# A change to a kernel

A Trainium2 kernel in raw Bass. Each change is traced through the code before it is run; then its result is given, and at the end why.

## The inputs

From the reference program:

~~~python
D_MODEL = 1024
BATCH = 1
SEQ = 256
DEPTH = 1
HEAD_DIM = 64
FOX_HEADS = D_MODEL // 2 // HEAD_DIM
RWKV_HEADS = D_MODEL // 2 // HEAD_DIM
FOX_WIDTH = FOX_HEADS * HEAD_DIM
RWKV_WIDTH = RWKV_HEADS * HEAD_DIM
D_MIX = FOX_WIDTH + RWKV_WIDTH
Q_BLOCK = 128
RMS_EPS = 1e-6
LNX_EPS = 64e-5
DECAY_LORA = max(32, int(round(1.8 * D_MODEL ** 0.5 / 32)) * 32)
ICLR_LORA = max(32, int(round(1.8 * D_MODEL ** 0.5 / 32)) * 32)
GATE_LORA = max(32, int(round(0.6 * D_MODEL ** 0.8 / 32)) * 32)
FOX_SPLITS = [FOX_WIDTH, FOX_WIDTH, FOX_WIDTH, FOX_WIDTH, FOX_HEADS, FOX_HEADS, FOX_HEADS]
RWKV_SPLITS = [RWKV_WIDTH, RWKV_WIDTH, RWKV_WIDTH, DECAY_LORA, ICLR_LORA, GATE_LORA]
FOX_COLS = sum(FOX_SPLITS)
RWKV_COLS = sum(RWKV_SPLITS)
D_IN_PROJ = FOX_COLS + RWKV_COLS
FORGET_BIAS_MEAN = 3.0
N_EXPERTS = 64
N_GROUPS = 8
TOPK_GROUPS = 4
TOP_K = 6
D_EXPERT = 256
D_SHARED = 256
ROUTED_SCALE = 2.5
EXPERT_BLOCK = 256
GROUP_HEADS = 4
N_GROUPS_2 = 4
N_IN = sum(IN_SIZES)
def setup_inputs(seed=0):
    out = dict(first_inputs(seed))
    for name, value in second_inputs(seed + 1).items():
        if name != "x":
            out[name + "_2"] = value
    return out
def setup_inputs(seed=0):
    import zlib
    import numpy as np
    out = dict(_drawn_inputs(seed))
    spreads = {}
    factors = {'fox_qn_g': 3.002,
     'fox_kn_g': 3.23,
     'rw_decay_up': 12.095,
     'mlstm_norm_2': 3.22,
     'hgrn_norm_2': 3.206,
     'ffn_conv_b_2': 8.0,
     'fox_on_g': 3.223,
     'rw_lnx_g': 3.026,
     'rw_lnx_b': 5.112}
    for name, (base, spread) in spreads.items():
        noise = np.random.default_rng([zlib.crc32(name.encode()), seed]).standard_normal(out[name].shape)
        drawn = base * np.exp(spread * noise) if base else spread * noise
        out[name] = jnp.asarray(drawn.astype(out[name].dtype))
    for name, factor in factors.items():
        out[name] = (out[name] * factor).astype(out[name].dtype)
    return out
~~~

## The kernel

This version passes the check below. Parts that the changes do not touch are left out, as marked.

~~~python
import math
from contextlib import ExitStack
import concourse.bass as bass
import numpy as np
from concourse import mybir
F32 = mybir.dt.float32
I32 = mybir.dt.int32
F32R = mybir.dt.float32r
ALU = mybir.AluOpType
ACT = mybir.ActivationFunctionType
AX = mybir.AxisListType
P = 128
T = 2
D = 1024
KT = D // P
BANK = 512
# ... lines 17 to 109 left out
def build(nc, A, consts, out):
# ... lines 111 to 114 left out
    ctx = ExitStack()
    def sb(name, shape, stack=ctx):
        return stack.enter_context(nc.sbuf_tensor(name, shape, F32))
    def stack_i32(stack, name, shape):
        return stack.enter_context(nc.sbuf_tensor(name, shape, I32))
    def stack_r(stack, name, shape):
        return stack.enter_context(nc.sbuf_tensor(name, shape, F32R))
    def sem(name):
        return ctx.enter_context(nc.semaphore(name))
    with ctx:
        RING = 2
        def with_low(name, shape, stack=ctx, low_shape=None):
            with ExitStack() as first:
                whole = sb(name, shape, first)
            return whole, stack_r(stack, name + "_12", low_shape or shape)
        ring, w_low = with_low("ring", [P, RING, KT * BANK + BANK])
# ... lines 131 to 136 left out
        ones = sb("ones", [1, P])
# ... lines 138 to 149 left out
        ada_sums = ring[:, 0, 0:4 * D]
        late_slot = (ring[:, 1, 0:2 * D], ring[:, 1, 2 * D:4 * D])
        h_scale, h_shift, norm1_cols = small[:, 24:32], small[:, 32:40], small[:, 40:48]
        rw_stack = ExitStack()
# ... lines 154 to 160 left out
        side_stack = ExitStack()
        with ExitStack() as ada:
            ada_ring = sb("ada_ring", [P, ADA_RING, 4 * BANK], ada)
        AUG = HD + 2
        with ExitStack() as before_heads:
# ... lines 166 to 177 left out
        wkv_stack = ExitStack()
# ... lines 179 to 189 left out
        with ExitStack() as in_heads:
# ... lines 191 to 203 left out
        p2_stack = ExitStack()
# ... lines 205 to 211 left out
        par_stack = ExitStack()
        with ExitStack() as shared:
# ... lines 214 to 221 left out
        moe_stack = ExitStack()
# ... lines 223 to 239 left out
        router_w = in_spare(P, KT, EXPERTS)
        router_b = in_spare(P, EXPERTS)
        score = in_spare(P, T, EXPERTS)
        sel = in_spare(P, T, EXPERTS)
        rt = in_spare(P, 6, T, EXPERTS)
        wts = in_spare(P, T, EXPERTS)
        assert taken[0] <= 2 * D
        taken[0] = 4 * D
        maskT = in_spare(EXPERTS, T * P)
        rankT = in_spare(EXPERTS, T * P)
        wtsT = in_spare(EXPERTS, T * P)
        of_chunk = in_spare(EXPERTS, 2, NC)
        assert taken[0] <= 6 * D
        rc = sb("rc", [P, 16], moe_stack)
        place = sb("place", [P, T, NC], moe_stack)
        weight = sb("weight", [P, T, NC], moe_stack)
        expert_of = stack_i32(moe_stack, "expert_of", [1, NC])
        tail_i = stack_i32(moe_stack, "tail_i", [1, 1])
        def gate_up_of(a, k):
            return a.rearrange("p (g k n) -> p g k n", g=2, k=KT)[:, :, k, :]
        def by_row(a, n):
            return a.rearrange("p (j k) -> p j k", k=n)
        def by_chunk(a, n):
            return a.rearrange("p (k j) -> p j k", k=n)
        xn_high = gains2_12[:, 2:4, :]
        hg_first = spare[:, 4 * D:4 * D + 12 * P].rearrange("p (k s c) -> p k s c", k=KT // 2, s=3)
        hg_last = xT[:, 0:KT // 2, :].rearrange("p k (s c) -> p k s c", s=2)
        y_high = mod_12[:, SC, :]
        y_low = xT_low[:, KT // 2:KT, :].rearrange("p k c -> p (k c)")
        pick = mod_12[:, SH, 0:BANK].rearrange("p (t c) -> p t c", t=T)
        putT = mod_12[:, SH, BANK:D].rearrange("p (b t c) -> p b t c", b=2, t=T)
        slot_w = rc[:, 10:12]
        silu_g = silu_c[:, 4:8, :].rearrange("p (t b) c -> p t (b c)", t=T)
        act_e = tmp[:, 0:BANK].rearrange("p (t c) -> p t c", t=T)
        act_eT = tmp[:, BANK:D].rearrange("p (t k c) -> p t k c", t=T, k=D_E // P)
        put = silu_c[:, 0:4, :].rearrange("p (b t) c -> p b t c", b=2)
        moe_stack.close()
# ... lines 277 to 282 stand in the diff
        e_row = sb("e_row", [GH, 2, T * P], mix_stack)
        qT2 = sb("qT2", [P, 2, T * P], mix_stack)
        kT2 = sb("kT2", [P, 2, T * P], mix_stack)
        v_aug = sb("v_aug", [P, T, GH, HD + 1], mix_stack)
        sc2 = sb("sc2", [P, 2, 3 * P], mix_stack)
        pr2 = sb("pr2", [P, 2, 3 * P], mix_stack)
        wT2 = sb("wT2", [P, 2, 3 * P], mix_stack)
        hg = sb("hg", [P, 5, T, GW], mix_stack)
        LF, HQ, HK, QK, HS = range(5)
        ex2 = sb("ex2", [P, 2, T * GW], mix_stack)
        fT = sb("fT", [P, 2, T * P], mix_stack)
        at = mod[:, SH, :].rearrange("p (a i c) -> p a i c", a=2, i=4)
        atx = mod[:, SC, 0:BANK].rearrange("p (a i c) -> p a i c", a=2, i=2)
        mem = (silu_c[:, :, :].rearrange("p k c -> p (k c)"), mod[:, GT, :])
        ckT = silu_c[:, :, :].rearrange("p (h b) c -> p h (b c)", h=CH)
        cv = mod[:, GT, :].rearrange("p (t c) -> p t c", t=T)
        mix_stack.close()
        end_stack = ExitStack()
        hbuf = sb("hbuf", [P, T, D], end_stack)
        cqT = sb("cqT", [P, CH, T * P], end_stack)
        scx = sb("scx", [P, 2, T, 2 * P], end_stack)
        prx = sb("prx", [P, 2, T, 2 * P], end_stack)
        prxT = sb("prxT", [P, 2, 4 * P], end_stack)
        cs = sb("cs", [P, 6, T * CH], end_stack)
        end_stack.close()
        par_stack.close()
        ffn_stack = ExitStack()
        hbuf_f = xn
        gateT = sb("gateT", [P, 2, 2, 2 + T * P], ffn_stack)
        convT = silu_c[:, :, :].rearrange("p (b i c) x -> p b i (c x)", b=2, i=2)
        siluT = mod[:, GT, :].rearrange("p (b i c) -> p b i c", b=2, i=2)
        actT, act_low = with_low("actT", [P, FT_TILES, T * P], ffn_stack)
        w_high = stack_r(ffn_stack, "w_high", [P, RING, KT * BANK])
        act_high = stack_r(ffn_stack, "act_high", [P, FT_TILES, T * P])
        xT_high = mod_12[:, 0:2, :].rearrange("p a (k c) -> p (a k) c", c=T * P)
        ffn_stack.close()
        p2_stack.close()
        bank = [ctx.enter_context(nc.psum_tensor(f"bank{i}", [P, BANK], F32)) for i in range(8)]
        w_full = [sem(f"w_full{i}") for i in range(RING)]
        lin_mm = sem("lin_mm")
# ... lines 323 to 356 left out
        vec_chain = sem("vec_chain")
# ... lines 358 to 447 left out
        in_high_made = sem("in_high_made")
# ... lines 449 to 460 left out
        def job(kind, w, lo, n, kt=KT, bias=None):
            dst = lambda slot: ring[:, slot, 0:kt * n].rearrange("p (k n) -> p k n", k=kt)
            parts = [(dst, A[w].rearrange("(k p) n -> p k n", p=P)[:, :, lo:lo + n])]
            if bias is not None:
                parts.append((lambda slot: ring[0:1, slot, KT * BANK:KT * BANK + n],
# ... lines 466 to 476 left out
        IN2_SLOT = len(jobs) + 1
        job("in2", "w_in_2", N_IN2 * BANK, IN2 - N_IN2 * BANK, bias="b_in_2")
        for w in ("w_ck_2", "w_cv_2"):
            job("cross", w, 0, CW)
        for h in range(2):
            job("mix", "w_mix_out_2", h * BANK, BANK)
        job("cross", "w_cq_2", 0, CW)
        job("co", "w_co_2", 0, D, kt=CW // P)
        J_OUT = len(IN_JOBS)
        N_OUT = dict(co=4)
        ROW_OF = (gate1, mod[:, SH, :], mod[:, SC, :], mod[:, GT, :])
        N_ROWS = 2 * len(ROW_OF)
        outputs = {}
        for j, (kind, *_rest) in enumerate(jobs):
            for t in range(N_OUT.get(kind, T)):
                outputs[(j, t)] = len(outputs)
            if j == J_OUT - 1:
                for i in range(N_ROWS):
                    outputs[(("row", i), 0)] = len(outputs)
            if kind == "in2":
                for i in range(N_IN2):
                    for t in range(T):
                        outputs[(("in2", i), t)] = len(outputs)
        for i in range(FF_JOBS):
            outputs[(len(jobs) + i, 0)] = len(outputs)
        J_IN2 = J_OUT + 2
        N_LATE = 4
        N_P2 = len(GAINS) - N_LATE - 2 + len(ROWS) + 3 + 2 + 1 + len(CONST_2)
        J_CK, J_CV, J_MIX = (J_IN2 + 1 + i for i in range(3))
        J_CQ, J_CO = J_MIX + 2, J_MIX + 3
        J_FFN = J_CO + 1
        assert J_FFN == len(jobs)
        UNIT = KT * 256
        units = []
        for i in range(FF_JOBS):
            for part in range(2):
                lo = part * D_FF + i * 256
                units.append((KT, A["w_ffn_in_2"].rearrange("(k p) n -> p k n", p=P)[:, :, lo:lo + 256]))
        for i in range(0, FT_TILES, 2):
# ... lines 516 to 521 stand in the diff
        def of_unit(a, u, lo=0, n=UNIT):
            lo += u % 2 * UNIT
            return a[:, (J_FFN + u // 2) % RING, lo:lo + n]
        def lin_bank(o):
            return o % 2 + 2 * (o in [outputs[(J_OUT + 1, t)] for t in range(T)]
                                or o in [outputs[(("row", i), 0)] for i in range(N_ROWS)])
        def after(j, t=0):
            return outputs[(j, t)] + 1
        def last_of(j):
            return after(j, N_OUT.get(jobs[j][0], T) - 1)
        TP_H = 0
        TP_AUG = 5
        TP_LORA = TP_AUG + 8
        TP_PROB = TP_LORA + 2
        TP_TIL = TP_PROB + HEADS
        TP_Y = TP_TIL + 8
        SC_CUMF = 0
        SC_FOX = (1, 2, 3, 4, 8, 12, 13, 15)
        SC_LORA = (5, 9)
        SC_CUM = (14, 16, 17)
        SC_GRAM = 18
        SC_ROUTER = SC_GRAM + 21
        SC_ROUTE = SC_ROUTER + 1
        SC_G2 = SC_ROUTE + 4
        SC_ML = SC_G2 + 1
        SC_MOBA = SC_ML + 2 * GH
        SC_HG = SC_MOBA + GH
        SC_X = SC_HG + 3 * (LEVELS + 1)
        TP_H2 = TP_Y + 4
        TP_IN2 = TP_H2 + 4
        TP_MEM = TP_IN2 + 4
        TP_ML = TP_MEM + 4
        TP_MOBA = TP_ML + 4
        TP_P2 = TP_MOBA + 2
        TP_HG = TP_P2 + GH
        TP_Y2 = TP_HG + LEVELS + 1
        TP_XN = TP_Y2 + 4
# ... lines 559 to 568 left out
        def _(sp):
            def stream(first, last):
                for j in range(first, last):
                    if j >= RING:
                        if J_IN2 < j <= J_IN2 + RING:
                            sp.wait_ge(lin_mm, after(("in2", N_IN2 - 1), T - 1))
                        else:
                            sp.wait_ge(lin_mm, last_of(j - RING))
                    for dst, src in jobs[j][4]:
                        sp.dma_start(dst(j % RING), src).then_inc(w_full[j % RING], 16)
# ... lines 579 to 606 left out
            def experts_of_pair(parity, e, gu_free, dn_free):
                gu_free()
                for c in range(2):
                    gate_up(ring[:, c, 0:GU_W] if parity == 0 else gu_odd[:, c, :],
# ... lines 611 to 632 left out
            for u in range(2 * N_IN2):
# ... lines 634 to 642 left out
                sp.dma_start(of_half(ring, u).rearrange("p (k n) -> p k n", n=BANK),
                             w[:, u % 2 * KT // 2:(u % 2 + 1) * KT // 2, c]).then_inc(full, 16)
                if u % 2:
                    sp.dma_start(ring[0:1, (IN2_SLOT + u // 2) % RING, KT * BANK:KT * BANK + BANK],
                                 A["b_in_2"][c].rearrange("(a n) -> a n", a=1)).then_inc(full, 16)
            stream(J_IN2 + 1, len(jobs))
            for u, (k, src) in enumerate(units):
# ... lines 650 to 657 left out
                sp.dma_start(of_unit(ring, u).rearrange("p (k n) -> p k n", k=k), src).then_inc(unit_full[u % 4], 16)
# ... lines 659 to 662 left out
        def _(act):
            chain = [0]
            def link(ins):
                chain[0] += 1
                ins.then_inc(act_chain, 1)
                act.wait_ge(act_chain, chain[0])
# ... lines 669 to 681 left out
            def lin_copy(j, t, dst):
                act.wait_ge(lin_mm, after(j, t))
                act.activation(dst, bank[lin_bank(outputs[(j, t)])][:, 0:jobs[j][2]], ACT.Copy).then_inc(lin_evac, 1)
            def lin_copy_heads(j, i, dst):
                act.wait_ge(lin_mm, after(j, i))
                act.activation(dst[:, 2 * i:2 * i + 2, :],
                               bank[outputs[(j, i)] % 2][:, :].rearrange("p (h c) -> p h c", h=2), ACT.Copy)\
# ... lines 689 to 702 left out
            for j in range(RING):
# ... lines 704 to 774 left out
            def scale_late(n):
                for u in range(late_n[0], late_n[0] + n):
                    act.wait_ge(ada_full[1 + u % 2], 16 * (u // 2 + 2))
                    act.activation(late_slot[u % 2], late_slot[u % 2], ACT.Copy,
# ... lines 779 to 808 left out
            for t in range(T):
                if t:
                    for i in range(N_ROWS):
                        act.wait_ge(lin_mm, after(("row", i)))
                        act.activation(ROW_OF[i // 2][:, i % 2 * BANK:(i % 2 + 1) * BANK],
                                       bank[lin_bank(outputs[(("row", i), 0)])][:, :], ACT.Copy).then_inc(lin_evac, 1)
                act.wait_ge(u_mm, 3 * t + 1)
                act.activation(rhs_u[:, 0, :], bank[2][:, :], ACT.Copy).then_inc(u_evac, 1)
                act.wait_ge(u_mm, 3 * t + 2)
                act.activation(rhs_u[:, 1, :], bank[3][:, :], ACT.Copy).then_inc(u_evac, 1)
                act.wait_ge(u_mm, 3 * t + 3)
                act.activation(y_rw[:, t, :], bank[2][:, :], ACT.Copy).then_inc(u_evac, 1)
# ... lines 821 to 830 left out
            for t in range(T):
                act.activation(xn_high[:, t, :], xn[:, t, :], ACT.Copy).then_inc(xn_high_made, 1)
# ... lines 833 to 840 left out
            for t in range(T):
                act.wait_ge(actT_mm, t + 1)
                act.activation(act_eT[:, t, :, :], bank[6 + t][:, 0:D_E].rearrange("p (k c) -> p k c", c=P),
                               ACT.Copy).then_inc(actT_copied, 1)
            def gathered(step, dst):
                for h in range(2):
                    act.wait_ge(gather_mm, step * 2 + h + 1)
                    act.activation(dst[:, 2 * h:2 * h + 2, :, :],
                                   bank[6 + h][:, :].rearrange("p (k s c) -> p k s c", k=2, s=2), ACT.Copy)\
                        .then_inc(gather_copied, 1)
            def move_odd():
                act.activation(hg_first[:, :, 1, :], hg_first[:, :, 2, :], ACT.Copy).then_inc(odd_moved, 1)
# ... lines 853 to 859 left out
            with act.Fori(0, QUADS) as i:
                for parity in range(2):
# ... lines 862 to 871 left out
                    act.activation(act_eT[:, 0, :, :], bank[5][:, 0:D_E].rearrange("p (k c) -> p k c", c=P),
                                   ACT.Copy).then_inc(actT_copied, 1)
                    act.wait_ge(spread_mm, p + 3)
                    for h in range(2):
                        act.wait_ge(down_mm, p * 2 + 1 + h)
                        act.activation(y_high[:, h * BANK:(h + 1) * BANK], bank[6 + h][:, :], ACT.Copy)\
                            .then_inc(y_copied, 1)
            with act.Fori(0, tail) as j:
                act.wait_ge(gu_mm, j * 2 + (PAIRS + 4))
                act.activation(silu_g[:, 0, :], bank[4][:, 0:D_E], ACT.Silu).then_inc(gate_act, 1)
                for h, dst in enumerate((hg_first, hg_last)):
                    act.wait_ge(gather_mm, j * 2 + (2 * PAIRS + 5 + h))
                    act.activation(dst[:, :, 0, :], bank[6 + h][:, :].rearrange("p (k c) -> p k c", c=P), ACT.Copy)\
                        .then_inc(gather_copied, 1)
                act.wait_ge(actT_mm, j + (PAIRS + 3))
                act.activation(act_eT[:, 0, :, :], bank[5][:, 0:D_E].rearrange("p (k c) -> p k c", c=P),
                               ACT.Copy).then_inc(actT_copied, 1)
                act.wait_ge(spread_mm, j + (PAIRS + 3))
                for h in range(2):
                    act.wait_ge(down_mm, j * 2 + (2 * PAIRS + 1 + h))
                    act.activation(y_high[:, h * BANK:(h + 1) * BANK], bank[6 + h][:, :], ACT.Copy)\
                        .then_inc(y_copied, 1)
            act.sem_inc(experts_copied, 1)
            for i, name in enumerate(GAINS):
                if 2 <= i < len(GAINS) - N_LATE:
                    act.dma_start(gain_of(i), bcast(A[name])).then_inc(p2_loaded, 16)
            for i, name in enumerate(ROWS):
                act.dma_start(rows2[:, i, :], bcast(A[name])).then_inc(p2_loaded, 16)
            for i in range(3):
                act.dma_start(rows2[:, 3 + i, :], bcast(A["sconv_w_2"][i])).then_inc(p2_loaded, 16)
            act.dma_start(conv_w[:, :, :], A["ffn_conv_w_2"]).then_inc(p2_loaded, 16)
            act.dma_start(conv_b[:, :], A["ffn_conv_b_2"]).then_inc(p2_loaded, 16)
            act.wait_ge(rel_made, 1)
            act.dma_start(rel[0:BUCKETS, :], A["rel_bias_2"]).then_inc(p2_loaded, 16)
            for name in CONST_2:
                act.dma_start(cst[name][:, :], consts[name]).then_inc(p2_loaded, 16)
            squares([x[:, 1, :]], [xn[:, 1, :]])
            rstd(small[:, 18:20], small[:, 16:18])
            act.wait_ge(x2_ready, 1)
            for t in range(T):
                act.dma_start(mem[t], A["mem_2"][t * P:(t + 1) * P, :]).then_inc(mem_loaded, 16)
            for i in range(len(GAINS) - N_LATE, len(GAINS)):
                act.dma_start(gain_of(i), bcast(A[GAINS[i]])).then_inc(late_gains, 16)
            squares([x[:, 1, :]], [xn[:, 1, :]])
# ... lines 916 to 921 stand in the diff
            act.wait_ge(tp_evac, TP_IN2 + 4)
# ... lines 923 to 928 stand in the diff
                if i < N_IN2 - 1:
                    in_high(2 * i + 2)
                    in_high(2 * i + 3)
                if i == 0:
                    rstd(small[:, 18:20], small[:, 16:18])
                for t in range(T):
                    act.wait_ge(lin_mm, after(("in2", i), t))
                    act.activation(z2[:, t, i * BANK:(i + 1) * BANK], bank[lin_bank(outputs[(("in2", i), t)])][:, :],
                                   ACT.Copy).then_inc(lin_evac, 1)
                if i == M_F // BANK:
                    act.wait_ge(lin_evac, after(("in2", i), 1))
                    f = ms[:, 0, :].rearrange("p (t h) -> p t h", t=T)
                    link(act.activation(f, z2[:, :, M_F:M_F + GH], ACT.Abs))
                    link(act.activation(ms[:, 1, :], ms[:, 0, :], ACT.Exp, scale=-1.0))
                    act.activation(ms[:, 2, :], ms[:, 1, :], ACT.Ln, bias=1.0).then_inc(ml_ln, 1)
            act.wait_ge(hankel_made, 1)
            for h in range(GH):
                row = rel_row[h:h + 1, :]
                act.dma_start(hankel[:, h, :], bass.AP(row.tensor, row.offset, [list(row.ap[0]), [1, P], [1, 2 * P]]))\
                    .then_inc(rel_copied, 16)
            act.wait_ge(lin_evac, after(("in2", N_IN2 - 1), 1))
            act.activation(z2[:, :, M_O:M_O + GW], z2[:, :, M_O:M_O + GW], ACT.Sigmoid).then_inc(z2_act, 1)
            act.activation(hg[:, LF, :, :], z2[:, :, H_F:H_F + GW], ACT.Sigmoid)
            act.activation(hg[:, HQ, :, :], z2[:, :, H_Q:H_Q + GW], ACT.Silu)
            act.activation(z2[:, :, H_G:H_G + GW], z2[:, :, H_G:H_G + GW], ACT.Silu).then_inc(hg_act, 1)
            act.wait_ge(m_ready, 1)
            act.activation(ms[:, 8, :], ms[:, 7, :], ACT.Exp, scale=-1.0).then_inc(m_exp, 1)
            for h in range(GH):
                act.wait_ge(d_ready, h + 1)
                if h >= 2:
                    act.wait_ge(w_ready, h - 1)
                act.activation(pr2[:, h % 2, 0:2 * P], sc2[:, h % 2, 0:2 * P], ACT.Exp, bias=ms[:, 5, h:h + 1])
                act.activation(pr2[:, h % 2, 2 * P:3 * P], sc2[:, h % 2, 2 * P:3 * P], ACT.Exp,
                               bias=ms[:, 5, GH + h:GH + h + 1]).then_inc(w_exp, 1)
            act.wait_ge(den_ready, 1)
            act.activation(ms[:, 10, :], ms[:, 9, :], ACT.Abs).then_inc(m_exp, 1)
            for h in range(GH):
# ... lines 966 to 1012 left out
            for i in range(4):
                act.wait_ge(lin_mm, after(J_CO, i))
                act.activation(hbuf[:, i // 2, (i % 2) * BANK:(i % 2 + 1) * BANK],
                               bank[outputs[(J_CO, i)] % 2][:, :], ACT.Copy).then_inc(lin_evac, 1)
# ... lines 1017 to 1027 left out
            def split_high(u):
                act.wait_ge(unit_full[u % 4], 16 * (u // 4 + 1))
                for q in range(0, UNIT, PIECE):
                    act.activation(of_unit(w_high, u, q, PIECE), of_unit(ring, u, q, PIECE), ACT.Copy)\
                        .then_inc(high_made, 1)
            def act_split_high(i):
                act.wait_ge(act_ready, i + 1)
                act.activation(act_high[:, 2 * i:2 * i + 2, :], actT[:, 2 * i:2 * i + 2, :], ACT.Copy)\
# ... lines 1036 to 1038 left out
            act.activation(xT_high, xT[:, :, :], ACT.Copy).then_inc(x_high_made, 1)
            split_high(1)
            for i in range(FF_JOBS):
# ... lines 1042 to 1044 left out
                act.activation(gateT[:, i % 2, :, 2:2 + T * P],
                               bank[outputs[(J_FFN + i, 0)] % 2][:, :].rearrange("p (i c) -> p i c", i=2),
                               ACT.Copy).then_inc(lin_evac, 1)
# ... lines 1048 to 1058 left out
            for t in range(T):
                act.wait_ge(ffn_mm, 2 * t + 2)
                for h in range(2):
                    ins = act.activation(hbuf_f[:, t, h * BANK:(h + 1) * BANK], bank[2 + 2 * t + h][:, :], ACT.Copy)
# ... lines 1063 to 1067 left out
        def _(pe):
            full = [0] * RING
# ... lines 1070 to 1072 left out
            def dense_tile(j, t, lhs, tiles=T, bias=False, part=(0, 1), bank_free=False):
                kind, lo, n, kt, parts, _ = jobs[j]
                if t == 0 and part[0] == 0:
                    full[j % RING] += 16 * len(parts)
                    pe.wait_ge(w_full[j % RING], full[j % RING])
# ... lines 1078 to 1080 left out
                for k in range(kt * part[0] // part[1], kt * (part[0] + 1) // part[1]):
                    mm = pe.matmul(bank[lin_bank(o)][:, 0:n], lhs(k, t), ring[:, j % RING, k * n:(k + 1) * n],
# ... lines 1083 to 1085 left out
                if bias:
                    mm = pe.matmul(bank[lin_bank(o)][:, 0:n], ones[0:1, :],
                                   ring[0:1, j % RING, KT * BANK:KT * BANK + n], start=False, stop=True)
# ... lines 1089 to 1092 left out
            def product(out, w, x, start, stop):
                pe.matmul(out, w[0], x[0], start=start, stop=False, skip_group_check=True)
                pe.matmul(out, w[0], x[1], start=False, stop=False, skip_group_check=True)
                return pe.matmul(out, w[1], x[0], start=False, stop=stop, skip_group_check=True)
# ... lines 1097 to 1218 left out
            for t in range(T):
# ... lines 1220 to 1274 left out
                def with_state(b, i):
                    if t == 0:
                        return
                    for pair in range(4):
                        pe.matmul(b[:, pair * P:(pair + 1) * P], tilT[:, pair, i, :], stateT[:, pair, :],
                                  start=(pair == 0), stop=False, skip_group_check=True)
# ... lines 1281 to 1286 left out
                for h in range(HEADS):
                    c = slice(h * HD, (h + 1) * HD)
                    mm = pe.matmul(bank[2][:, c], gram[:, slot(h), 2, :], V(h), start=(t == 0), stop=True,
                                   skip_group_check=True)
# ... lines 1291 to 1298 left out
                for h in range(HEADS):
                    c = slice(h * HD, (h + 1) * HD)
                    pe.matmul(bank[2][:, c], gram[:, slot(h), 1, :], rhs_u[:, 1, c], start=(t == 0), stop=False,
                              skip_group_check=True)
                    mm = pe.matmul(bank[2][:, c], gram[:, slot(h), 3, :], V(h), start=False, stop=True,
                                   skip_group_check=True)
# ... lines 1305 to 1374 left out
            for t in range(T):
                pe.wait_ge(actT_copied, t + 1)
                for h in range(2):
                    for k in range(D_E // P):
                        lo = k * D + h * BANK
                        mm = pe.matmul(bank[2 * t + h][:, :], act_eT[:, t, k, :], sh_dn[:, lo:lo + BANK],
                                       start=(k == 0), stop=False, skip_group_check=True)
# ... lines 1382 to 1398 left out
            def spread(p, prev, last=False):
                pe.wait_ge(y_split, p * 2 + 4)
                pe.wait_ge(put_copied, p + 1)
                for t in range(T):
                    for h in range(2):
                        pe.matmul(bank[2 * t + h][:, :], putT[:, prev, t, :],
                                  y_high[:, h * BANK:(h + 1) * BANK], start=False, stop=False, skip_group_check=True)
                        mm = pe.matmul(bank[2 * t + h][:, :], putT[:, prev, t, :], y_low[:, h * BANK:(h + 1) * BANK],
                                       start=False, stop=last, skip_group_check=True)
# ... lines 1408 to 1435 left out
            with pe.Fori(0, QUADS) as i:
                for parity in range(2):
# ... lines 1438 to 1442 left out
                    gate_up_products((lambda c: ring[:, c, 0:GU_W]) if parity == 0 else (lambda c: gu_odd[:, c, :]), parity)\
# ... lines 1444 to 1459 left out
            with pe.Fori(0, tail) as j:
# ... lines 1461 to 1464 left out
                gate_up_products(lambda c: ring[:, c, 0:GU_W], 0).then_inc(gu_mm, 2)
                pe.wait_ge(pick_ready, j * 2 + (2 * QUADS + 6))
                pe.wait_ge(y_split, p * 2 + 4)
                for k in range(KT):
                    out_k = bank[6 + k // 4][:, k % 4 * P:(k % 4 + 1) * P]
                    for t in range(T):
                        pe.matmul(out_k, xn_high[:, t, k * P:(k + 1) * P], pick[:, t, 0:P], start=(t == 0), stop=False)
                        mm = pe.matmul(out_k, xn_low[:, t, k * P:(k + 1) * P], pick[:, t, 0:P], start=False,
                                       stop=(t == T - 1))
                    if k % 4 == 3:
                        mm.then_inc(gather_mm, 1)
                pe.wait_ge(put_copied, p + 1)
                pe.wait_ge(act_made, p + 3)
                act_transposes()
                spread(p, 1).then_inc(spread_mm, 1)
                pe.wait_ge(dn_full[0], j * 32 + (QUADS + 1) * 32)
                pe.wait_ge(actT_copied, p + 3)
                for h in range(2):
                    pe.wait_ge(gather_copied, j * 2 + (2 * PAIRS + 5 + h))
                    down_products(h, 0)
                pe.wait_ge(put_ready, p * 4 + 12)
                put_transpose(p + 1, 0)
            spread(tail + PAIRS, 1, last=True).then_inc(experts_added, 1)
            pe.wait_ge(experts_copied, 1)
            transpose_all(xn, layer=3)
            pe.wait_ge(tp_evac, TP_IN2 + 4)
            dense(J_IN2, xTk, bias=True)
            pe.wait_ge(x_low_made, 1)
            for u in range(2 * N_IN2):
                for t in range(T):
                    o = outputs[(("in2", u // 2), t)]
                    b = bank[lin_bank(o)]
                    if u % 2 == 0:
                        pe.wait_ge(lin_evac, o - 1)
                    for i in range(KT // 2):
                        k = u % 2 * KT // 2 + i
                        if t == 0 and i * BANK % PIECE == 0:
                            pe.wait_ge(in_low_made, u * PIECES + i * BANK // PIECE + 1)
# ... lines 1503 to 1510 stand in the diff
                    mm.then_inc(in_done, 1)
            def dense_T_quarter(j, i, quarter):
                h, first = quarter // 2, quarter % 2 * KT // 2
                o = outputs[(j, i)]
                if quarter == 0:
                    if i == 0:
                        full[j % RING] += 16 * len(jobs[j][4])
                        pe.wait_ge(w_full[j % RING], full[j % RING])
                    pe.wait_ge(lin_evac, o - 1)
                for k in range(first, first + KT // 2):
                    lo = k * CW + (2 * i + h) * CHD
                    mm = pe.matmul(bank[o % 2][:, h * 2 * P:(h + 1) * 2 * P], ring[:, j % RING, lo:lo + CHD],
                                   xT[:, k, :], start=(k == 0), stop=(k == KT - 1))
                if quarter == 3:
                    mm.then_inc(lin_mm, 1)
            def keys_values_part(n):
                i, quarter = n // 4, n % 4
                if i < 2:
                    dense_T_quarter(J_CK, i, quarter)
                else:
                    dense_tile(J_CV, i - 2, xTk, part=(quarter, 4))
            pe.wait_ge(p2_loaded, 16 * N_P2)
            pe.matmul(bank[2][0:GH, 0:3 * P], rel[:, :], cst["bucket"][:, :], start=True, stop=True).then_inc(rel_mm, 1)
            pe.wait_ge(ml_logf, 1)
            b = score_bank()
            pe.matmul(b[:, 0:GH], cst["triu"][:, :], ms[:, 3, 0:GH], start=True, stop=True)
            pe.matmul(b[:, GH:2 * GH], cst["triu"][:, :], ms[:, 3, GH:2 * GH], start=True, stop=False)
            pe.matmul(b[:, GH:2 * GH], ones_pp[:, :], ms[:, 3, 0:GH], start=False, stop=True).then_inc(sc_mm, 1)
            transpose_all(mem, layer=4)
            pe.wait_ge(e_ready, 1)
            transposes([(t * P, (t + 1) * P, GH, ms[:, 5, t * GH:(t + 1) * GH]) for t in range(T)])
            def pair_transposes(lo):
                transposes([((2 * pair + t) * P, (2 * pair + t + 1) * P, P, z2[:, t, lo + pair * P:lo + (pair + 1) * P])
                            for pair in range(2) for t in range(T)])
            pair_transposes(M_Q)
            pair_transposes(M_K)
            pe.wait_ge(m_row, 1)
# ... lines 1548 to 1678 left out
            full[J_CO % RING] += 16
            pe.wait_ge(w_full[J_CO % RING], full[J_CO % RING])
            for t in range(T):
                for h in range(2):
                    o = outputs[(J_CO, 2 * t + h)]
                    pe.wait_ge(lin_evac, o - 1)
                    for k in range(CW // P):
                        lo = k * D + h * BANK
                        mm = pe.matmul(bank[o % 2][:, :], xTk(k, t), ring[:, J_CO % RING, lo:lo + BANK],
# ... lines 1688 to 1692 left out
            for i in range(FF_JOBS):
                o = outputs[(J_FFN + i, 0)]
                pe.wait_ge(lin_evac, o - 1)
                for part in range(2):
# ... lines 1697 to 1700 left out
                    for half in range(2):
                        for k in range(KT):
                            if half == 0 and k * 256 % PIECE == 0:
                                pe.wait_ge(low_made, u * PIECES + k * 256 // PIECE + 1)
                            mm = product(b[:, half * 2 * P:(half + 1) * 2 * P],
                                         [of_unit(w, u, k * 256 + half * P, P) for w in (w_high, w_low)],
                                         (xT_high[:, k, :], xT_low[:, k, :]), k == 0, k == KT - 1)
                    mm.then_inc(up_mm if part else lin_mm, 1)
            for i in range(0, FT_TILES, 2):
                u = 2 * FF_JOBS + i // 2
                pe.wait_ge(act_low_made, i // 2 + 1)
                for t in range(T):
                    for h in range(2):
                        for k in range(2):
                            if t == h == 0:
                                pe.wait_ge(low_made, u * PIECES + k + 1)
                            mm = product(bank[2 + 2 * t + h][:, :],
                                         [a[:, i + k, t * P:(t + 1) * P] for a in (act_high, act_low)],
                                         [of_unit(w, u, k * D + h * BANK, BANK) for w in (w_high, w_low)],
# ... lines 1720 to 1725 left out
        def _(pool):
            n = [0]
            def link(ins):
                n[0] += 1
                ins.then_inc(pool_chain, 1)
                pool.wait_ge(pool_chain, n[0])
            pool.wait_ge(mu_loaded, 16)
            for i, j in enumerate((J_LORA, J_R, J_KR, J_VR)):
# ... lines 1734 to 1739 left out
                link(pool.tensor_tensor(prev, prev, z, ALU.subtract))
# ... lines 1741 to 1755 left out
            for lo, hi in SHIFT_PARTS:
                pool.dma_start(conv[lo + 1:hi + 1, 1, :, :], conv[lo:hi, 0, :, :]).then_inc(conv_shift, 16)
            pool.dma_start(conv[2:P, 2, :, :], conv[0:P - 2, 0, :, :]).then_inc(conv_shift, 16)
            pool.dma_start(conv[0:1, 1, 1, :], conv[P - 1:P, 0, 0, :]).then_inc(conv_shift, 16)
            pool.dma_start(conv[0:2, 2, 1, :], conv[P - 2:P, 0, 0, :]).then_inc(conv_shift, 16)
        @block.vector
        def _(dve):
            chain = [0]
            def link(ins):
                chain[0] += 1
                ins.then_inc(vec_chain, 1)
                dve.wait_ge(vec_chain, chain[0])
# ... lines 1768 to 1789 left out
            dve.memset(ones[:, :], 1.0).then_inc(ones_ready, 1)
# ... lines 1791 to 1825 left out
            dve.tensor_tensor(fs[:, 5, 0:16], fs[:, 1, 0:16], fs[:, 4, 0:16], ALU.subtract).then_inc(logf_ready, 1)
# ... lines 1827 to 1831 left out
            for t in range(T):
                kv = z_fox[:, t, 512:1536]
                prev = kv_prev[:, t, :]
                link(dve.tensor_tensor(prev, prev, kv, ALU.subtract))
# ... lines 1836 to 1931 left out
            def shifted_decay(t):
                dve.wait_ge(rw_exp, 2 * t + 1)
                link(dve.tensor_tensor(y_rw[:, t, :], bank[6 + SC_CUM[t] % 2][:, :], logw[:, t, :], ALU.subtract))
# ... lines 1935 to 2048 left out
            for t in range(T):
# ... lines 2050 to 2055 left out
                link(dve.tensor_tensor(heads(y), heads(y), per_head(ws[:, 4, 8 * t:8 * t + 8]), ALU.subtract))
# ... lines 2057 to 2143 left out
            for t in range(T):
                dve.wait_ge(xn_high_made, t + 1)
                dve.tensor_tensor(xn_low[:, t, :], xn[:, t, :], xn_high[:, t, :].bitcast(F32), ALU.subtract)\
# ... lines 2147 to 2171 left out
            link(dve.tensor_tensor(rc[0:EXPERTS, 1:2], rc[0:EXPERTS, 2:3], rc[0:EXPERTS, 0:1], ALU.subtract))
# ... lines 2173 to 2178 left out
            link(dve.tensor_scalar(minus, over_no, rc[0:EXPERTS, 1:2], 1.0, ALU.subtract, ALU.add))
# ... lines 2180 to 2229 left out
            def y_remainder(h):
                c = slice(h * BANK, (h + 1) * BANK)
                dve.tensor_tensor(y_low[:, c], bank[6 + h][:, :], y_high[:, c].bitcast(F32), ALU.subtract)\
# ... lines 2233 to 2257 left out
                                      place[:, t, bass.ds(j * 2 + (EXPERTS + 2), 2)].unsqueeze(2).broadcast_to([P, 2, CS]),
                                      ALU.is_equal).then_inc(pick_ready, 1)
                dve.wait_ge(gate_act, p + 3)
                dve.wait_ge(actT_mm, p + 2)
                dve.wait_ge(put_copied, p + 1)
                weighted_act(0)
                make_put(p + 1, 0)
                for h in range(2):
                    dve.wait_ge(y_copied, p * 2 + 5 + h)
                    dve.wait_ge(spread_mm, p + 3)
                    y_remainder(h)
                dve.tensor_copy(putT[:, 1, :, :], putT[:, 0, :, :]).then_inc(put_moved, 1)
                dve.wait_ge(put_moved, j + 1)
                split_put(p + 1, 0)
            dve.wait_ge(experts_added, 1)
            for t in range(T):
                for h in range(2):
                    c = slice(h * BANK, (h + 1) * BANK)
                    link(dve.tensor_tensor(tmp[:, c], bank[2 * t + h][:, :], mod[:, GT, c], ALU.mult))
                link(dve.tensor_tensor(x[:, t, :], x[:, t, :], tmp[:, :], ALU.add))
            dve.sem_inc(x2_ready, 1)
            FINAL, MIX_PRE, MIX_POST, MEM, CROSS_PRE, CROSS_POST, FFN_PRE, FFN_POST = range(8)
            def norm_into(dst, src, g, by_act=1, ready=None):
                rows = lambda a, t: a[t] if isinstance(a, tuple) else a[:, t, :]
                sums_of_squares(lambda t: rows(src, t), by_act)
                rsqrt_mean(small[:, 16:18], small[:, 16:18], D, RMS_EPS)
                for t in range(T):
                    link(dve.scalar_tensor_tensor(rows(dst, t), rows(src, t), small[:, 18 + t:19 + t],
                                                  gain_of(g), ALU.mult, ALU.mult))
                    if ready is not None:
                        dve.sem_inc(ready, 1)
            def add_normed(src, g):
                norm_into(src, src, g, by_act=2)
                for t in range(T):
                    link(dve.tensor_tensor(x[:, t, :], x[:, t, :], src[:, t, :], ALU.add))
            dve.wait_ge(first_gains, 32)
            norm_into(x, x, FINAL)
# ... lines 2295 to 2300 stand in the diff
                    dve.tensor_tensor(at_piece(w_low), at_piece(ring), at_piece(w_high_in).bitcast(F32), ALU.subtract)\
                        .then_inc(in_low_made, 1)
            dve.wait_ge(x_high_made, 1)
            dve.wait_ge(lin_mm, after(J_IN2, 1))
            dve.tensor_tensor(xT_low[:, :, :], xT[:, :, :], xT_high.bitcast(F32), ALU.subtract).then_inc(x_low_made, 1)
            for u in range(4):
                in_low(u)
            dve.wait_ge(p2_loaded, 16 * N_P2)
# ... lines 2309 to 2315 stand in the diff
                    dve.wait_ge(ml_ln, 1)
                    link(dve.tensor_scalar(col(3), z2[:, :, M_F:M_F + GH], 0.0, None, ALU.min))
                    link(dve.tensor_tensor(ms[:, 3, :], ms[:, 3, :], ms[:, 2, :], ALU.subtract))
                    dve.sem_inc(ml_logf, 1)
            dve.wait_ge(rel_mm, 1)
            link(dve.tensor_copy(rel_row[:, :], bank[2][0:GH, 0:3 * P]))
            dve.sem_inc(hankel_made, 1)
            dve.wait_ge(sc_mm, SC_G2 + 1)
            link(dve.tensor_copy(ms[:, 4, :], bank[6 + SC_G2 % 2][:, 0:T * GH]))
# ... lines 2325 to 2330 stand in the diff
                tp_n[0] += 1
                dve.wait_ge(tp_mm, g + 1)
                return bank[4 + g % 2]
            def pair_copy(dst):
                dve.tensor_copy(dst[:, :, :], next_tp()[:, :].rearrange("p (i c) -> p i c", i=2)).then_inc(tp_evac, 1)
            link(dve.tensor_copy(e_row[:, 0, :], next_tp()[0:GH, 0:T * P]))
            dve.sem_inc(tp_evac, 1)
            link(dve.tensor_tensor_scan(e_row[:, 1, :], e_row[:, 0, :], e_row[:, 0, :], 0.0, ALU.max, ALU.max))
            dve.sem_inc(m_row, 1)
            pair_copy(qT2)
            pair_copy(kT2)
            dve.wait_ge(lin_evac, after(("in2", (C_H + GW - 1) // BANK), 1))
            link(dve.tensor_tensor(conv[:, 0, :, :], z2[:, :, C_C:C_C + GW], z2[:, :, C_H:C_H + GW], ALU.mult))
            dve.sem_inc(conv_prod, 1)
            link(dve.tensor_copy(ms[:, 6, :], next_tp()[:, 0:T * GH]))
            dve.sem_inc(tp_evac, 1)
            link(dve.tensor_tensor(ms[:, 7, :], ms[:, 6, :], ms[:, 4, :], ALU.add))
            dve.sem_inc(m_ready, 1)
            for t in range(T):
                link(dve.tensor_copy(v_aug[:, t, :, 0:HD], z2[:, t, M_V:M_V + GW].rearrange("p (h d) -> p h d", d=HD)))
            link(dve.memset(v_aug[:, :, :, HD:HD + 1], 1.0))
            for h in range(GH):
                n = SC_ML + 2 * h
                dve.wait_ge(sc_mm, n + 1)
                if h >= 2:
                    dve.wait_ge(w_exp, h - 1)
                a = bank[6 + n % 2]
                dve.tensor_tensor(sc2[:, h % 2, 0:2 * P], a[:, 0:2 * P], cst["causal_t"][:, 0:2 * P], ALU.add)
                link(dve.tensor_tensor(sc2[:, h % 2, 2 * P:3 * P], a[:, P:2 * P], cst["causal_t"][:, 2 * P:3 * P], ALU.add))
                dve.sem_inc(sc_evac, 1)
                dve.sem_inc(d_ready, 1)
                dve.wait_ge(sc_mm, n + 2)
                dve.wait_ge(w_exp, h + 1)
                if h >= 2:
                    dve.wait_ge(o_mm, h - 1)
                link(dve.scalar_tensor_tensor(wT2[:, h % 2, :], bank[6 + (n + 1) % 2][:, 0:3 * P], HD ** -0.5,
                                              pr2[:, h % 2, :], ALU.mult, ALU.mult))
# ... lines 2368 to 2397 left out
            def hgrn_gates():
                lb = rows2[:, 2, :]
                link(dve.tensor_tensor(lb, lb, lb, ALU.subtract))
# ... lines 2401 to 2404 left out
                link(dve.tensor_tensor(lb, tmp[:, 0:GW], tmp[:, 0:GW], ALU.subtract))
# ... lines 2406 to 2413 left out
                link(dve.tensor_tensor(hg[:, QK, :, :], hg[:, HQ, :, :], hg[:, HK, :, :], ALU.subtract))
            def short_conv(t):
                dve.wait_ge(conv_shift, 80)
                taps = [conv[:, i, t, :] for i in range(3)]
# ... lines 2418 to 2550 left out
            def split_low(u):
                for q in range(PIECES):
                    dve.wait_ge(high_made, u * PIECES + q + 1)
                    at_piece = lambda a: of_unit(a, u, q * PIECE, PIECE)
                    dve.tensor_tensor(at_piece(w_low), at_piece(ring), at_piece(w_high).bitcast(F32), ALU.subtract)\
                        .then_inc(low_made, 1)
            def act_split_low(i):
                dve.wait_ge(act_high_made, i + 1)
                c = slice(2 * i, 2 * i + 2)
                dve.tensor_tensor(act_low[:, c, :], actT[:, c, :], act_high[:, c, :].bitcast(F32), ALU.subtract)\
# ... lines 2561 to 2563 left out
            dve.tensor_tensor(xT_low[:, :, :], xT[:, :, :], xT_high.bitcast(F32), ALU.subtract).then_inc(x_low_made, 1)
# ... lines 2565 to 2620 left out
~~~

## The check

Each version is built for the chip and then run in the instruction-level simulator with its race detector on. The run must end, and the outputs must be finite and agree with the reference within bounds. A version can fail by a data race, a semaphore race, a deadlock, NaN or inf, wrong values, a read of memory that it has not written, or a refusal by the build. The simulator fills memory that was never written with NaN and refuses most reads of bytes that still belong to an earlier tile.

## Change 1, to the kernel above

~~~diff
--- before.py
+++ after.py
@@ -277,6 +277,9 @@
         mix_stack = ExitStack()
         z2 = sb("z2", [P, T, IN2], mix_stack)
         ms = sb("ms", [P, 28, T * GH], mix_stack)
+        with ExitStack() as bias_stack:
+            bias_high = stack_r(bias_stack, "bias_high", [1, 2, BANK])
+            ones_high = stack_r(bias_stack, "ones_high", [1, P])
         conv = sb("conv", [P, 3, T, GW], mix_stack)
         with ExitStack() as projection:
             w_high_in = stack_r(projection, "w_high_in", [P, RING, KT * BANK])
@@ -516,6 +519,8 @@
             units.append((2, A["w_ffn_out_2"].rearrange("(k p) n -> p k n", p=P)[:, i:i + 2, :]))
         PIECE = 1024
         PIECES = UNIT // PIECE
+        def bias_row(a, u):
+            return a[0:1, (IN2_SLOT + u // 2) % RING, KT * BANK:KT * BANK + BANK]
         def of_half(a, u, lo=0, n=UNIT):
             lo += u % 2 * UNIT
             return a[:, (IN2_SLOT + u // 2) % RING, lo:lo + n]
@@ -916,6 +921,8 @@
             rstd(small[:, 18:20], small[:, 16:18])
             def in_high(u):
                 act.wait_ge(in_full[u % 4], (u // 4 + 1) * (32 if u % 2 else 16))
+                if u % 2:
+                    act.activation(bias_high[0:1, u // 2 % 2, :], bias_row(ring, u), ACT.Copy)
                 for q in range(0, UNIT, PIECE):
                     act.activation(of_half(w_high_in, u, q, PIECE), of_half(ring, u, q, PIECE), ACT.Copy)\
                         .then_inc(in_high_made, 1)
@@ -923,6 +930,7 @@
             act.activation(xT_high, xT[:, :, :], ACT.Copy).then_inc(x_high_made, 1)
             for t in range(T):
                 lin_copy(J_IN2, t, z2[:, t, N_IN2 * BANK:IN2])
+            act.activation(ones_high[:, :], ones[:, :], ACT.Copy)
             in_high(0)
             in_high(1)
             for i in range(N_IN2):
@@ -1503,8 +1511,9 @@
                         mm = product(b[:, :], [a[:, k, t * P:(t + 1) * P] for a in (xT_high, xT_low)],
                                      [of_half(w, u, i * BANK, BANK) for w in (w_high_in, w_low)], k == 0, False)
                     if u % 2:
-                        mm = pe.matmul(b[:, :], ones[0:1, :],
-                                       ring[0:1, (IN2_SLOT + u // 2) % RING, KT * BANK:KT * BANK + BANK],
+                        pe.matmul(b[:, :], ones_high[0:1, :], bias_high[0:1, u // 2 % 2, :],
+                                  start=False, stop=False, skip_group_check=True)
+                        mm = pe.matmul(b[:, :], ones_high[0:1, :], bias_row(w_low, u),
                                        start=False, stop=True, skip_group_check=True)
                         mm.then_inc(lin_mm, 1)
                 if u % 2 == 0:
@@ -2295,6 +2304,10 @@
             norm_into(xn, x, MIX_PRE, ready=xn_ready)
             untranspose()
             def in_low(u):
+                if u % 2:
+                    dve.wait_ge(in_high_made, u * PIECES + 1)
+                    dve.tensor_tensor(bias_row(w_low, u), bias_row(ring, u),
+                                      bias_high[0:1, u // 2 % 2, :].bitcast(F32), ALU.subtract)
                 for q in range(PIECES):
                     dve.wait_ge(in_high_made, u * PIECES + q + 1)
                     at_piece = lambda a: of_half(a, u, q * PIECE, PIECE)
@@ -2309,7 +2322,6 @@
             dve.wait_ge(mem_loaded, 32)
             norm_into(mem, mem, MEM, by_act=0, ready=xn_ready)
             col = lambda i: ms[:, i, :].rearrange("p (t h) -> p t h", t=T)
-            link(dve.memset(conv[:, :, 0, :], 0.0))
             for u in range(4, 2 * N_IN2):
                 in_low(u)
                 if u == 2 * (M_F // BANK + 2) + 1:
@@ -2325,6 +2337,7 @@
             dve.sem_inc(sc_evac, 1)
             link(dve.tensor_tensor(col(5), z2[:, :, M_I:M_I + GH], col(4), ALU.subtract))
             dve.sem_inc(e_ready, 1)
+            link(dve.memset(conv[:, :, 0, :], 0.0))
             untranspose()
             def next_tp():
                 g = tp_n[0]
~~~

### Trace

1. Hunks in order.
 - Allocation: `bias_high` [1, 2, 512] and `ones_high` [1, 128], both F32R, in `bias_stack`, which closes before `conv` is allocated, so they alias the start of `conv`.
 - Helper `bias_row(a, u)`: row 0, slot `(IN2_SLOT + u // 2) % RING`, columns 4096 to 4607.
 - ACT `in_high`: for odd u, copies the ring bias row into `bias_high` slot `u // 2 % 2`.
 - ACT: copies `ones` to `ones_high` before `in_high(0)`.
 - PE: one F32 bias matmul becomes two F32R ones, with `bias_high` and with `bias_row(w_low, u)`.
 - DVE `in_low`: for odd u, waits on `in_high_made` and writes `bias_row(w_low, u)`.
 - DVE: the memset of `conv[:, :, 0, :]` leaves its place before `in_low(4)` and goes after `e_ready`.

2. Space. GH is 4 and HD is 64, and the `GW` slices (four heads of 64) give 256. `conv` holds 3·2·256·4 = 6144 bytes per partition. The new pair takes 2·512·4 + 128·4 = 4608 bytes. They end inside `conv` and do not reach `w_high_in`, so no growth results.

3. Does `w_low` have a bias row? `with_low("ring", [P, RING, KT * BANK + BANK])` gives no `low_shape`, so `w_low` has the same 4608 columns per slot. The F32 tensor is opened in a stack that closes at once, so `w_low` takes the same bytes as `ring`. The new DVE subtract is therefore in place: it reads the ring row and `bias_high`, and writes the row as F32R. Input and output cover the same elements at the same addresses, as in the piece subtract next to it. Both inputs start on partition 0, so the Trainium skill's warning about Vector inputs in different quadrants does not apply.

4. Can the in-place write precede the ACT read of the row? For u=1, `in_high` waits `in_full[1]` for 32, which covers both DMAs of an odd unit. It copies the bias and then makes PIECES = 2048/1024 = 2 pieces, each with an increment. DVE waits `u * PIECES + 1` = 3. Unit 0 gave 2 increments, so the third comes from unit 1's first piece, issued after the bias copy. The Trainium skill states that the ScalarE queue is strict FIFO, and increments attached to engine instructions fire on completion. The copy is therefore behind that increment. For u=5 the value is 11, which again is the first piece of that unit.

5. Does PE see both bias operands? At t=0, i=0 PE waits `in_low_made` for `u * PIECES + 0 + 1`. DVE issues the bias subtract before that piece on its FIFO queue, so unit 1's value 3 implies it is complete. The bias matmuls come after i=3, whose waits have reached `u * PIECES + 2`. `bias_high` was written before the `in_high_made` that DVE met. `ones_high` was written on ACT before `in_high(0)`, hence also before. The source `ones` was written by `dve.memset(ones...)` with `ones_ready`, far back; ACT's `lin_copy(J_IN2, ...)` waits follow PE's bias matmul with `ones`, which orders that read.

6. Is a `bias_high` slot overwritten while PE reads it? Units 1, 3, 5, 7 use slots 0, 1, 0, 1. `in_high(1)` comes before the loop and `in_high(3)` at i=0. At i=1, `in_high(5)` writes slot 0, read by unit 1's matmuls of `("in2", 0)`. In iteration i=0 ACT already did `act.wait_ge(lin_mm, after(("in2", 0), t))` for both t, and that increment hangs on the second, later bias matmul. A middle trip i=2 writes slot 1 after waiting for group 1 in the previous trip. The final write, in iteration N_IN2-2, has the same guard. DVE's reads of the old slot precede PE's use of it, so they are covered as well.

7. Ring reload. SP's waits in that loop are left out. Unit u's bias row has the same final reader position as formerly: the last matmul of each t, which carries `lin_mm`. The new ACT and DVE accesses all precede that matmul through step 5, so any wait that protected the old PE read protects them too.

8. Aliasing with `conv`: who writes `conv` while the bias pair is alive? The old memset between `in_low(3)` and `in_low(4)` would have zeroed parts of them, and it has been moved. Its new place follows `dve.wait_ge(sc_mm, SC_G2 + 1)`. The increment SC_G2+1 comes from PE's cumulative matmuls, printed after the whole `for u in range(2 * N_IN2)` loop. MATMULs complete in program order by the Trainium skill, so every bias matmul has finished. The last ACT writes precede those matmuls, and DVE's own reads of `bias_high` lie behind several `link` waits. Does anything else write `conv` earlier? `link(dve.tensor_tensor(conv[:, 0, :, :], ...))` comes later on DVE, and the printed Pool shift DMAs read `conv[..., 0, ...]`, whose product is announced by `conv_prod` still later.

9. Does the move leave `conv` unfilled? The memset is still before the product and `conv_prod`, with `link` on both. Row 0 of tap 1 and rows 0 to 1 of tap 2 at t=0 still get zeros before the shift DMAs overwrite other rows. `e_ready` is raised before the memset. `untranspose()` keeps its order.

10. Earlier owners of the aliased bytes. ACT now writes there earlier than the memset did, after both `lin_copy(J_IN2, t, ...)` waits. PE's `dense(J_IN2)` follows the experts' last `spread` and the transposes of `xn`, which DVE makes after consuming the expert sums. PE and DVE uses of expert tiles are thus behind. The allocations in the left-out MoE lines cannot be placed exactly. Nothing printed shows a late user, and `z2` and `w_high_in` on either side are written at nearly the same time.

11. Numbers and operands. Each bias matmul pairs F32R with F32R: K=1, 128 stationary columns, 512 output columns in one bank, `start=False`. They accumulate where `product` set the bits with `k == 0`. High plus remainder times exact 1.0 restores the bias to about the precision of the weights. The output row is on one partition, and each F32R operand is written by ACT or DVE under its F32R name. The first bias matmul has `stop=False` and the second `stop=True`. Neither engine gains a wait that leads back to itself: DVE's new wait equals the one it meets next.

12. Forecast: no fault follows from the printed lines. The riskiest new access is the aliased `bias_high` under `conv`; the moved memset behind `dve.wait_ge(sc_mm, SC_G2 + 1)` closes it, and the slot reuse is closed by ACT's `lin_mm` waits. What remains is the unseen tile previously at those bytes. The version is expected to pass.

Verdict before the run: it passes the check (chance of passing: 86 in 100).

### Result

The version passed the check. It also gave the right result on a Trainium2 chip.

## Why change 1 passed

A near version failed with a data race:

~~~text
RaceCondition: Single-core race (core 0)
WRITE(conv) without proper synchronization with prior op READ(ones_high) which is PE instruction #2791, but this WRITE is only synchronized with PE instructions through #2739.
Prior Instruction I-2897 :  PE Matmult out=[dt.float32@bank1_set:[[512, 128], [1, 512]]] in=[dt.float32r@ring_12_set+4096:[[9216, 1], [1, 512]], dt.float32r@ones_high_set:[[128, 1], [1, 128]]] start_tensor_calc=False stop_tensor_calc=True tile_size=(32, 128) tile_position=(0, 0)  update:S[lin_mm]++1
Current Instruction I-6678 : DVE Memset out=[dt.float32@conv_set:[[1536, 128], [512, 3], [1, 256]]] mode=Const constant=0  update:S[vec_chain]++1
~~~

From that version to this one:

~~~diff
--- before.py
+++ after.py
@@ -2323,5 +2323,4 @@
             norm_into(mem, mem, MEM, by_act=0, ready=xn_ready)
             col = lambda i: ms[:, i, :].rearrange("p (t h) -> p t h", t=T)
-            link(dve.memset(conv[:, :, 0, :], 0.0))
             for u in range(4, 2 * N_IN2):
                 in_low(u)
@@ -2339,4 +2338,5 @@
             link(dve.tensor_tensor(col(5), z2[:, :, M_I:M_I + GH], col(4), ALU.subtract))
             dve.sem_inc(e_ready, 1)
+            link(dve.memset(conv[:, :, 0, :], 0.0))
             untranspose()
             def next_tp():
~~~

The version could most easily have broken at the bytes shared by `bias_high`, `ones_high` and `conv`. `bias_stack` closes before `conv` is allocated. `conv` then spans 1536 words per partition, and the pair covers words 0 to 1151 if both start at the same place.

`conv[:, :, 0, :]` is words 0 to 255, 512 to 767 and 1024 to 1279. The last run covers all of `ones_high`.

The near version differs only in where the memset stands: between `in_low(3)` and `in_low(4)`. The message names that DVE memset against a PE matmul reading `ones_high`, ordered only through PE #2739.

One group is 48 product matmuls plus 4 bias matmuls. 2739 + 52 = 2791, so the named read is likely the last matmul of group 0, and the known order likely ends at `dve.wait_ge(lin_mm, after(J_IN2, 1))`, if waits are not numbered.

In the passing version the memset follows `dve.wait_ge(sc_mm, SC_G2 + 1)`. PE raises that count after the whole unit loop, and a skill page says MATMULs complete in program order. The memset still precedes the `conv` product and `conv_prod`.

The deciding rule comes from the code and the message: a buffer over reused bytes needs a wait that covers the last reader of the old name on another engine.

The trace in hindsight. Step 8 decided it: it found that the old memset place would have hit the live pair, and that the `sc_mm` wait closes the new one. Step 6 rightly closes the slot reuse. Step 11 is false in "The output row is on one partition": the bias matmul writes `b[:, :]`, and the message gives `[[512, 128], [1, 512]]`, so 128 partitions; the legality of the operands is unaffected. Steps 7 and 10 rested partly on left-out lines, the SP reload waits and the earlier MoE tiles; the pass settles both doubts for this check, and the right result on the chip agrees.

To carry over. When new buffers are laid over bytes of a later tile, check every early initialisation of that tile, memsets included, for a wait that covers the last read of the new buffers on every engine that reads them.
